# A change to a kernel

A Trainium2 kernel in raw Bass. Each change is traced through the code before it is run; then its result is given, and at the end why.

## The inputs

From the reference program:

~~~python
D_MODEL = 1024
BATCH = 1
SEQ = 512
DEPTH = 2
DEC_BATCH = 8
DEC_SEQ = 4
PAST_LEN = 2048
PAGE_SIZE = 128
N_MIXERS = 2
N_ATTN_LAYERS = (DEPTH + 1) // 2
N_CONV_LAYERS = DEPTH // 2
HEAD_DIM = 64
N_HEADS = D_MODEL // HEAD_DIM
N_KV_HEADS = 4
GQA_GROUP = N_HEADS // N_KV_HEADS
WINDOW = 128
BLOCK = WINDOW
WIN_BUF = min(WINDOW, PAST_LEN)
CONV_WIDTH = 31
D_CONV = D_MODEL
N_GROUPS = 4
EXPERTS_PER_GROUP = 8
N_EXPERTS = N_GROUPS * EXPERTS_PER_GROUP
TOP_K_IN_GROUP = 2
D_EXPERT = D_MODEL // 4
EPS = 1e-6
NEG_INF = -1e30
kernel_name = 'hybrid_swa_sink_conformer_hmoe_step'
_drawn_inputs = setup_inputs
def setup_inputs(seed: int = 0) -> dict:
    key = jax.random.key(seed)
    ks = jax.random.split(key, 32)
    f32 = jnp.float32
    def nrm(k, shape, scale):
        return jax.random.normal(k, shape, f32) * scale
    qkv_out = (N_HEADS + 2 * N_KV_HEADS) * HEAD_DIM
    return {
        'x_prompt': nrm(ks[0], (BATCH, SEQ, D_MODEL), 1.0),
        'x_sample': nrm(ks[1], (DEC_BATCH, DEC_SEQ, D_MODEL), 1.0),
        'cache_k': nrm(ks[2], (N_ATTN_LAYERS, DEC_BATCH, WIN_BUF, N_KV_HEADS, HEAD_DIM), 1.0),
        'cache_v': nrm(ks[3], (N_ATTN_LAYERS, DEC_BATCH, WIN_BUF, N_KV_HEADS, HEAD_DIM), 1.0),
        'state_conv': nrm(ks[4], (N_CONV_LAYERS, DEC_BATCH, CONV_WIDTH - 1, D_CONV), 1.0),
        'w_qkv': nrm(ks[5], (N_ATTN_LAYERS, D_MODEL, qkv_out), D_MODEL ** -0.5),
        'w_o': nrm(ks[6], (N_ATTN_LAYERS, N_HEADS * HEAD_DIM, D_MODEL), (N_HEADS * HEAD_DIM) ** -0.5),
        'attn_sinks': nrm(ks[7], (N_ATTN_LAYERS, N_HEADS), 0.5),
        'w_pw1': nrm(ks[8], (N_CONV_LAYERS, D_MODEL, 2 * D_CONV), D_MODEL ** -0.5),
        'b_pw1': nrm(ks[9], (N_CONV_LAYERS, 2 * D_CONV), 0.02),
        'w_dw': nrm(ks[10], (N_CONV_LAYERS, CONV_WIDTH, D_CONV), CONV_WIDTH ** -0.5),
        'b_dw': nrm(ks[11], (N_CONV_LAYERS, D_CONV), 0.02),
        'conv_ln_g': 1.0 + nrm(ks[12], (N_CONV_LAYERS, D_CONV), 0.02),
        'conv_ln_b': nrm(ks[13], (N_CONV_LAYERS, D_CONV), 0.02),
        'w_pw2': nrm(ks[14], (N_CONV_LAYERS, D_CONV, D_MODEL), D_CONV ** -0.5),
        'b_pw2': nrm(ks[15], (N_CONV_LAYERS, D_MODEL), 0.02),
        'norm_mix_g': 1.0 + nrm(ks[16], (DEPTH, D_MODEL), 0.02),
        'norm_ffn_g': 1.0 + nrm(ks[17], (DEPTH, D_MODEL), 0.02),
        'w_group_router': nrm(ks[18], (DEPTH, D_MODEL, N_GROUPS), D_MODEL ** -0.5),
        'b_group_router': nrm(ks[19], (DEPTH, N_GROUPS), 0.01),
        'w_expert_router': nrm(ks[20], (DEPTH, D_MODEL, N_EXPERTS), D_MODEL ** -0.5),
        'b_expert_router': nrm(ks[21], (DEPTH, N_EXPERTS), 0.01),
        'w_gate': nrm(ks[22], (DEPTH, N_EXPERTS, D_MODEL, D_EXPERT), D_MODEL ** -0.5),
        'w_up': nrm(ks[23], (DEPTH, N_EXPERTS, D_MODEL, D_EXPERT), D_MODEL ** -0.5),
        'w_down': nrm(ks[24], (DEPTH, N_EXPERTS, D_EXPERT, D_MODEL), D_EXPERT ** -0.5),
        'final_norm_g': 1.0 + nrm(ks[25], (D_MODEL,), 0.02),
    }
def setup_inputs(seed=0):
    import zlib
    import numpy as np
    out = dict(_drawn_inputs(seed))
    spreads = {}
    factors = {}
    for name, (base, spread) in spreads.items():
        noise = np.random.default_rng([zlib.crc32(name.encode()), seed]).standard_normal(out[name].shape)
        drawn = base * np.exp(spread * noise) if base else spread * noise
        out[name] = jnp.asarray(drawn.astype(out[name].dtype))
    for name, factor in factors.items():
        out[name] = (out[name] * factor).astype(out[name].dtype)
    return out
~~~

## The kernel

This version passes the check below. Parts that the changes do not touch are left out, as marked.

~~~python
from contextlib import ExitStack
import numpy as np
import concourse.bass as bass
from concourse import mybir
from concourse.alu_op_type import AluOpType as ALU
F32 = mybir.dt.float32
F32R = mybir.dt.float32r
I32 = mybir.dt.int32
U32 = mybir.dt.uint32
ACT = mybir.ActivationFunctionType
AX_X = mybir.AxisListType.X
ds = bass.ds
P = 128
D = 1024
KT = D // P
NP, NB, NQ = 512, 8, 4
NS = NB * NQ
T = NP + NS
TH = T // 2
NT = 5
H, HKV, DH = 16, 4, 64
G4 = H // HKV
WIN = 128
# ... lines 24 to 27 left out
NG, EG, NE = 4, 8, 32
NR = NG + NE
F = 256
CAP = 64
HALF = D // 2
NCH = NE + 1
CHUNKS = -(-T // CAP)
PAIRS = 2 * T
# ... lines 36 to 39 left out
RING = 5
# ... lines 41 to 45 left out
def rows_of(t):
    return P if t < 4 else NS
class Steps:
    def __init__(self, eng, sem, start=0):
        self.eng, self.sem, self.start, self.n = eng, sem, start, 0
    def wait_before_last(self):
        self.eng.wait_ge(self.sem, self.start + self.n - 1)
    def done(self, ins):
        ins.then_inc(self.sem, 1)
        self.n += 1
    def wait(self):
        self.eng.wait_ge(self.sem, self.start + self.n)
    def link(self, ins):
        self.done(ins)
        self.wait()
def after(eng, sem, n):
    if not (isinstance(n, int) and n <= 0):
        eng.wait_ge(sem, n)
def settle(eng, sem):
    eng.sem_inc(sem, 1)
def hybrid_step(nc, x_prompt, x_sample, cache_k, cache_v, state_conv, w_qkv, w_o, attn_sinks,
# ... lines 67 to 74 left out
    def sem(name):
        in_use.append(nc.alloc_semaphore(name))
        return in_use[-1]
# ... lines 78 to 81 left out
    with ctx:
        ps = ctx.enter_context(nc.psum_tensor("ps", [P, 8, 512], F32))
        x_T = sb("x_T", [P, KT, T])
        at = {}
# ... lines 86 to 88 left out
        ring = sb("ring", [P, 3, 6144])
# ... lines 90 to 95 left out
        areaC = sb("areaC", [P, KT * T])
        at["S"] = nc.sbuf_base
        areaS = sb("areaS", [P, 5120])
        ident = sb("ident", [P, P])
        ones = sb("ones", [P, P])
        before = sb("before", [P, P])
        slot_no = sb("slot_no", [P, CAP])
# ... lines 103 to 111 left out
        pair_rows = nc.dram_tensor("pair_rows", [PAIRS, D], F32, kind="Internal").ap()
# ... lines 113 to 129 left out
        NK = WIN + NS
# ... lines 131 to 134 left out
        half = lambda a: a.rearrange("p (c t) -> p c t", c=2)
        x_prompt2 = x_prompt.rearrange("b t d -> (b t) d")
        x_sample2 = x_sample.rearrange("b t d -> (b t) d")
        slot = lambda s: (ring[:, s, 0:4096], ring[:, s, 4096:6144]) if s < 3 else \
            (areaA[:, 0:4096], wring[:, :, :, :].rearrange("p a k n -> p (a k n)")) if s == 3 else (h_flat[:, 0:4096], areaS[:, 3072:5120])
        ring_gate = lambda s: slot(s)[0][:, 0:2048].rearrange("p (k f) -> p k f", f=F)
        ring_up = lambda s: slot(s)[0][:, 2048:4096].rearrange("p (k f) -> p k f", f=F)
# ... lines 142 to 145 left out
        def first_columns(sp, name, w, at, landed=None):
# ... lines 147 to 160 left out
        def attention_stage():
# ... lines 162 to 222 left out
            probs_turned, probs_kept, mixed = sem("probs_turned"), sem("probs_kept"), sem("mixed")
# ... lines 224 to 226 left out
            s_mixed, s_normed = sem("sample_mixed"), sem("sample_normed")
# ... lines 228 to 233 stand in the diff
            v_bank = lambda t: ps[:, 2 + t // 2, (t % 2) * 256:(t % 2 + 1) * 256] if t < 4 else ps[0:NS, 7, 256:512]
# ... lines 235 to 265 left out
            with nc.Block() as block:
                @block.sync
                def _(sp):
# ... lines 269 to 302 left out
                    sp.dma_start(b_rows[:, 0:NG], b_group_router[0:1, :].to_broadcast([P, NG])).then_inc(route_landed[0], 16)
                    sp.dma_start(b_rows[:, NG:NR], b_expert_router[0:1, :].to_broadcast([P, NE])).then_inc(route_landed[0], 16)
# ... lines 305 to 310 stand in the diff
                        load_down(sp, 0, s, s)
                    for s in range(2):
                        sp.wait_ge(projected[s], NW // 2)
# ... lines 314 to 319 stand in the diff
                    c.done(gp.memset(ident[:, :], 0.0))
# ... lines 321 to 459 left out
                    def turn(j, n):
                        pe.wait_ge(normed, 4 * j + n + 1)
                        after(pe, probs_kept, 4 * j + n - 1)
                        for a in range(2):
                            for c in halves_of(n):
                                mm = pe.transpose(turned_bank(n)[:, a, c, :], probs[:, j % 2, n, a, c * P:(c + 1) * P], ident[:, :])
                        mm.then_inc(probs_turned, 1)
# ... lines 467 to 929 left out
        def conv_stage():
# ... lines 931 to 959 left out
            VEC_OPS = CW - VEC_FIRST
# ... lines 961 to 1281 left out
                def gpsimd(self, gp):
                    for k in range(0, KT, 2):
                        cols.x_low(gp, c_T, k)
# ... lines 1285 to 1324 left out
                    def turn(n):
                        for s in range(2):
                            pe.wait_ge(added[s], n)
                            cols.multiply(pe, s, n)
                            sums(2 * n + s - 2, s, isinstance(n, int) and n == 1 and s == 0, False)
# ... lines 1330 to 1367 left out
                    def add(n, last):
                        for s in range(2):
                            v.wait_ge(cols.projected[s], n + 1)
                            xs = half(x_T[:, ds(2 * n + s, 1), :].rearrange("p k t -> p (k t)"))
                            off = chan[:, ds(2 * n + s, 1), V_BPW2:V_BPW2 + 1].rearrange("p k n -> p (k n)")
                            v.scalar_tensor_tensor(xs, ps[:, 2 * s:2 * s + 2, 0:TH], off, xs,
                                                   ALU.add, ALU.add).then_inc(added[s], 1)
                            if not last:
                                cols.low(v, s, n + 1)
# ... lines 1377 to 1423 left out
        picked = [part(NT * NE).rearrange("p (t e) -> p t e", t=NT) for _ in range(2)]
# ... lines 1425 to 1427 left out
        hot = part(NT * NE).rearrange("p (t e) -> p t e", t=NT)
        match = part(2 * NT * CAP).rearrange("p (c s) -> p c s", s=CAP)
        far, tok_of, pair_of = part(NE), part(NCH), part(NCH)
        pair_no, rank, rank_next, weight = part(2 * NT), part(2 * NT), part(2 * NT), part(2 * NT)
        g_top, g_sum, e_top, e_next, tie = part(NT), part(NT), part(NT), part(NT), part(NT)
        g_exp, g_hot, g_rev = part(NT * NG).rearrange("p (t g) -> p t g", t=NT), part(NT * NG).rearrange("p (t g) -> p t g", t=NT), part(NE)
        counts, over, fullest_hot, most, spill, fullest = part(NE), part(2 * NE), part(NE), part(1), part(1), part(1)
        spill_int, order_int = part(1).bitcast(I32), part(NE).bitcast(I32)
        tok_seq, pair_seq = part(NCH), part(NCH)
# ... lines 1437 to 1443 stand in the diff
        gateup = v_rows
# ... lines 1445 to 1449 left out
        def half_row_numbers(v, steps, number, n, at):
            fars, pairs, toks = far[:, 0:n], pair_of[:, at:at + n], tok_of[:, at:at + n]
            steps.link(v.tensor_scalar(fars, number, 0.0, FAR, ALU.is_equal, ALU.mult))
            steps.link(v.scalar_tensor_tensor(pairs, number, -1.0, fars, ALU.add, ALU.add))
            steps.link(v.tensor_scalar(fars, pairs, float(T), -float(T), ALU.is_ge, ALU.mult))
            steps.link(v.tensor_tensor(toks, pairs, fars, ALU.add))
            steps.link(v.tensor_scalar(toks, toks, 2.0, half_col, ALU.mult, ALU.add))
# ... lines 1457 to 1466 stand in the diff
                for a in range(2):
                    mm = pe.matmul(table(bank)[a * CAP:(a + 1) * CAP, :], match[:, c, :], tagged[c // NT][:, c % NT, :],
                                   start=(c == 0), stop=(c == 2 * NT - 1))
            mm.then_inc(table_made, 1)
        def route_stage(l, finished=()):
# ... lines 1472 to 1487 left out
            with nc.Block() as block:
# ... lines 1489 to 1525 left out
                    def turn(t):
                        r, b = rows_of(t), h_banks[t % 3]
                        if t == 1:
                            pe.wait_ge(inverted, 3)
                        if t >= 3:
                            pe.wait_ge(h_scaled, t - 2)
                        for k in range(KT):
                            mm = pe.transpose(ps[0:r, b + k // 4, (k % 4) * P:(k % 4 + 1) * P],
                                              h_T[:, k, t * P:t * P + r], ident[:, :])
                        mm.then_inc(turned, 1)
# ... lines 1536 to 1571 left out
                def _(v):
# ... lines 1573 to 1627 left out
                    for c in range(2):
# ... lines 1629 to 1635 stand in the diff
                self.e, self.s, self.q, self.odd = e, e % RING, e // RING, e % 2
                self.position = FULL if e == AGAIN else e - (e > AGAIN)
                self.ws, self.wq = self.position % RING, self.position // RING
            def shift(self, d):
# ... lines 1640 to 1662 stand in the diff
                    first_columns(sp, "pw1", w_pw1[0], (0, D))
                def scalar(self, act):
# ... lines 1665 to 1709 stand in the diff
                        r = rows_of(t)
# ... lines 1711 to 1744 stand in the diff
                                             bias=eps_col[0:r]).then_inc(rooted, 1)
                def vector(self, v):
                    def add_up(i):
# ... lines 1748 to 1762 stand in the diff
                    v.wait_ge(final_gain_landed, 16)
# ... lines 1764 to 1769 left out
        def expert_stage(l):
# ... lines 1771 to 1789 left out
            def spill_of(eng):
                eng.wait_ge(fullest_ready, 1)
                return eng.value_load(spill_int[0:1, 0:1], min_val=0, max_val=2 * NE)
            def turn_rows(pe, s, odd):
                for j in range(4):
                    mm = pe.transpose(ps[:, odd, j * P:(j + 1) * P], rows_in[:, s, j * P:(j + 1) * P], ident[:, :])
                return mm
            def gate_and_up(pe, s, odd, ws, halves_landed=None):
                for k in range(KT):
                    if halves_landed and k % (KT // 2) == 0:
                        pe.wait_ge(halves_landed[k // (KT // 2)], 32)
                    rows = rows_T[:, s, k % 4, (k // 4) * CAP:(k // 4 + 1) * CAP]
                    pe.matmul(ps[0:CAP, 2 + odd, 0:F], rows, ring_gate(ws)[:, k, :], start=(k == 0), stop=(k == KT - 1))
                    mm = pe.matmul(ps[CAP:P, 2 + odd, 0:F], rows, ring_up(ws)[:, k, :], start=(k == 0), stop=(k == KT - 1))
                return mm
            turned_hid = ps[:, 4, 0:2 * P].rearrange("p (k a r) -> p k a r", k=2, a=2)
            def turn_hidden(pe, s):
                by_part = gateup[:, s, :].rearrange("p (f k) -> p k f", k=2)
# ... lines 1808 to 1810 left out
            def down(pe, s, odd, ws):
                for k in range(2):
                    for c in range(2):
                        mm = pe.matmul(ps[c * CAP:(c + 1) * CAP, 5 + odd, :], hid_T[:, s, k, :],
                                       ring_down(ws)[:, k, c * HALF:(c + 1) * HALF], start=(k == 0), stop=(k == 1))
                return mm
            def keep_turned(s, odd):
                return nc.scalar.activation(rows_T[:, s].rearrange("p j r -> p (j r)"), ps[:, odd, :], ACT.Copy)
            def keep_gateup(s, odd):
                return nc.scalar.activation(gateup[:, s, :], ps[:, 2 + odd, 0:F], ACT.Copy)
            def silu_gate(s):
                return nc.scalar.activation(gated[:, s], turned_hid[:, :, 0, :], ACT.Silu)
            def times_up(v, s):
# ... lines 1824 to 1829 stand in the diff
                settle(gp, pool_settled)
                return gp.indirect_dma_start(rows_in[:, s, :], None, h_half_rows, bass.IndirectOffsetOnAxis(idx[:, s:s + 1], 0),
                                             bounds_check=2 * T - 1, oob_is_err=False)
            def scatter(gp, s):
# ... lines 1834 to 1844 stand in the diff
                    if l == 1:
                        sp.dma_start(final_gain, final_norm_g.rearrange("(a n) -> a n", a=1).to_broadcast([P, D])).then_inc(final_gain_landed, 16)
                    def load(position, expert):
                        before = position - RING
# ... lines 1849 to 1852 left out
                        else:
                            for a in range(2):
                                ks = slice(a * KT // 2, (a + 1) * KT // 2)
                                for dst, w in ((ring_gate, w_gate), (ring_up, w_up)):
                                    src = w[l, ds(expert, 1)].rearrange("e (p k) f -> p (e k) f", p=P)[:, ks, :]
                                    sp.dma_start(dst(position % RING)[:, ks, :], src).then_inc(last_half_landed[a], 16)
                        sp.wait_ge(down_done, free + 1)
                        load_down(sp, l, expert, position % RING)
# ... lines 1861 to 1869 stand in the diff
                    def fetch(x):
# ... lines 1871 to 1875 left out
                    def store(x):
                        after(gp, scattered[x.s], 16 * x.q)
                        fill_idx(gp, x.s, x.e, pair_ready, pair_of if x.e < RING else pair_seq, RING)
                        gp.wait_ge(pair_ready, x.e + 1)
                        gp.wait_ge(out_kept, x.e + 1)
                        scatter(gp, x.s).then_inc(scattered[x.s], 16)
# ... lines 1882 to 1890 left out
                    for e in range(NCH):
# ... lines 1892 to 1895 left out
                        if e == FULL - 1:
                            gp.tensor_copy(idx[:, 2 * RING:2 * RING + 1], reload_no).then_inc(reload_ready, 1)
                            gp.wait_ge(gateup_done, FULL + 1)
                            gp.wait_ge(reload_ready, 1)
                            reload(slot(FULL % RING)[0][:, 0:2048], w_gate, gateup_again)
                            reload(slot(FULL % RING)[0][:, 2048:4096], w_up, gateup_again)
# ... lines 1902 to 1913 stand in the diff
                        pe.wait_ge(gathered[x.s], 16 * x.q + 16)
                        after(pe, turned_kept, x.e - 1)
                        turn_rows(pe, x.s, x.odd).then_inc(turned, 1)
# ... lines 1917 to 1920 left out
                    def out(x):
                        pe.wait_ge(hid_kept, x.e + 1)
                        if x.e == AGAIN:
                            pe.wait_ge(down_again, 16)
                        else:
                            pe.wait_ge(down_landed[l][x.ws], 16 * x.wq + 16)
                        after(pe, out_kept, x.e - 1)
                        down(pe, x.s, x.odd, x.ws).then_inc(down_done, 1)
                    def step(x, first, final):
                        if not final:
# ... lines 1931 to 1936 stand in the diff
                        elif not final:
                            pe.wait_ge(gateup_landed[l][x.ws], 32 * x.wq + 32)
                        after(pe, gateup_kept, x.e - 1)
# ... lines 1940 to 1946 stand in the diff
# ... lines 1947 to 1951 left out
                def _(act):
# ... lines 1953 to 1956 left out
                    def hidden(x):
                        act.wait_ge(hid_turned, x.e + 1)
                        after(act, hid_kept, x.e - RING + 1)
                        silu_gate(x.s).then_inc(silued, 1)
                    def step(x, first, final):
                        if not final:
# ... lines 1963 to 1974 stand in the diff
                def _(v):
                    def out(x):
                        v.wait_ge(down_done, x.e + 1)
                        after(v, scattered[x.s], 16 * x.q)
                        keep_out(v, x.s, x.odd).then_inc(out_kept, 1)
                    def hidden(x):
                        v.wait_ge(silued, x.e + 1)
                        after(v, down_done, x.e - RING + 1)
                        times_up(v, x.s).then_inc(hid_kept, 1)
                    def step(x, first, final):
# ... lines 1985 to 1990 stand in the diff
# ... lines 1991 to 2031 left out
                    spilled = everywhere(v, step)
# ... lines 2033 to 2036 left out
# ... lines 2037 to 2046 stand in the diff
                        with eng.Fori(0, CHUNKS - 1) as j:
                            if before_round:
# ... lines 2049 to 2060 stand in the diff
                        fill_idx(gp, 0, e, o["idx_ready"], tok_of, 0)
# ... lines 2062 to 2064 left out
                        gp.wait_ge(o["out_kept"], n + 1)
# ... lines 2066 to 2075 stand in the diff
                        pe.wait_ge(o["turned_kept"], n + 1)
                        pe.wait_ge(o["landed"], 48 * n + 48)
                        gate_and_up(pe, 0, 0, 0).then_inc(o["gateup_done"], 1)
# ... lines 2079 to 2093 left out
                def vector(self, v, spilled):
                    def table_of(j):
# ... lines 2096 to 2102 stand in the diff
                        times_up(v, 0).then_inc(o["hid_kept"], 1)
                        v.wait_ge(o["down_done"], n + 1)
                        keep_out(v, 0, 0).then_inc(o["out_kept"], 1)
# ... lines 2106 to 2142 left out
~~~

## The check

Each version is built for the chip and then run in the instruction-level simulator with its race detector on. The run must end, and the outputs must be finite and agree with the reference within bounds. A version can fail by a data race, a semaphore race, a deadlock, NaN or inf, wrong values, a read of memory that it has not written, or a refusal by the build. The simulator fills memory that was never written with NaN and refuses most reads of bytes that still belong to an earlier tile.

## Change 1, to the kernel above

~~~diff
--- before.py
+++ after.py
@@ -228,6 +228,7 @@
             s_o_turned, s_o_kept, s_o_high, s_o_ready = sem("sample_o_turned"), sem("sample_o_kept"), sem("sample_o_high"), sem("sample_o_ready")
             added = [sem(f"w_o_added{s}") for s in range(2)]
             x_squared, summed = sem("w_o_squared"), sem("w_o_summed")
+            pairs_filled = sem("pairs_filled")
             gateup_landed[0] = [nc.alloc_semaphore(f"gateup_landed0{s}") for s in range(RING)]
             down_landed[0] = [nc.alloc_semaphore(f"down_landed0{s}") for s in range(RING)]
             route_landed[0], route_scaled[0] = nc.alloc_semaphore("route_weights_landed0"), nc.alloc_semaphore("route_weights_scaled0")
@@ -305,6 +306,12 @@
                     for i in range(6, NW):
                         sp.wait_ge(w_ready[i % 2], i // 2)
                         load_weights(sp, i)
+                        if i < 10:
+                            c, a = (i - 6) // 2, (i - 6) % 2
+                            sp.dma_start(pair_rows[c * T + a * NP // 2:c * T + (a + 1) * NP // 2, :],
+                                         x_prompt2[a * NP // 2:(a + 1) * NP // 2, :]).then_inc(pairs_filled, 16)
+                            if a:
+                                sp.dma_start(pair_rows[c * T + NP:(c + 1) * T, :], x_sample2).then_inc(pairs_filled, 16)
                     sp.wait_ge(s_mixed, 1)
                     for s in range(2):
                         load_gateup(sp, 0, s, s)
@@ -314,6 +321,7 @@
                     load_gateup(sp, 0, 2, 2)
                     load_down(sp, 0, 2, 2)
                     sp.wait_ge(kv_stored, 16 * (4 + 2 * NB))
+                    sp.wait_ge(pairs_filled, 16 * 6)
                 @block.gpsimd
                 def _(gp):
                     c = Steps(gp, const_step)
@@ -1437,7 +1445,8 @@
         swap_hot, swapped, order, expert_no, picked_no = part(NE), part(1), part(NE), part(NE), part(NE)
         moved, kept, shift_no, reload_no = part(2), part(2), part(1), part(1)
         assert off[0] <= 3072, off[0]
-        final_gain, final_gain_landed = areaC[:, 3 * D:4 * D], nc.alloc_semaphore("final_gain_landed")
+        late_T = areaC[:, 2560:2560 + T]
+        final_gain, final_gain_landed = areaC[:, 2560 + T:2560 + T + D], nc.alloc_semaphore("final_gain_landed")
         rows_in = areaC[:, 0:RING * HALF].rearrange("p (s n) -> p s n", s=RING)
         rows_T = areaB[:, 0:2560].rearrange("p (s j r) -> p s j r", s=RING, j=4)
         rows_out = areaB[:, 2560:5120].rearrange("p (s n) -> p s n", s=RING)
@@ -1457,10 +1466,10 @@
             steps.link(v.tensor_scalar(pairs, pairs, 2.0, half_col, ALU.mult, ALU.add))
         TABLE_STEPS = 6
         table = lambda bank: ps[:, bank, 256:256 + NE]
-        def make_table(v, steps, match_ready, table_made, n):
+        def make_table(v, steps, match_ready, table_made, n, bank):
             match_slots(v, rank, match_ready)
             v.wait_ge(table_made, n + 1)
-            half_row_numbers(v, steps, table(3), NE, 0)
+            half_row_numbers(v, steps, table(bank), NE, 0)
         def table_matmuls(pe, match_ready, j, table_made, bank):
             for c in range(2 * NT):
                 pe.wait_ge(match_ready, 2 * NT * j + c + 1)
@@ -1629,7 +1638,7 @@
                         s.link(v.tensor_tensor(hot, picked[c], ranks, ALU.mult))
                         s.link(v.tensor_reduce(rank[:, c * NT:(c + 1) * NT], hot, AX_X, ALU.add))
                     s.link(v.tensor_copy(counts, count_cols))
-                    make_table(v, s, match_ready, table_made, 0)
+                    make_table(v, s, match_ready, table_made, 0, 3)
         FULL, AGAIN = 18, 20
         class Tile:
             def __init__(self, e):
@@ -1640,23 +1649,26 @@
                 return Tile(self.e + d)
         tile_of = lambda position: position + (position >= AGAIN)
         flat = ring[:, :, :].rearrange("p s n -> p (s n)")
-        pairs = flat[:, 0:NT * 2 * D].rearrange("p (t c n) -> p t c n", t=NT, c=2)
+        pair = lambda t: ring[:, 0 if t < 3 else 2, (t % 3) * 2 * D:(t % 3 + 1) * 2 * D].rearrange("p (c n) -> p c n", c=2)
         pairs_landed = {}
         def load_pairs(sp, l):
             by_choice = pair_rows.rearrange("(c t) n -> t c n", c=2)
             for t in ORDER:
                 r = rows_of(t)
-                sp.dma_start(pairs[0:r, t], by_choice[t * P:t * P + r]).then_inc(pairs_landed[l][t], 16)
+                sp.dma_start(pair(t)[0:r], by_choice[t * P:t * P + r]).then_inc(pairs_landed[l][t], 16)
         ORDER = (NT - 1,) + tuple(range(NT - 1))
-        x_rows = flat[:, NT * 2 * D:NT * 3 * D].rearrange("p (t n) -> p t n", t=NT)
         diag = areaB[:, 0:NT * P].rearrange("p (t n) -> p t n", t=NT)
         square = areaC[:, D:2 * D]
         ssq, rstd_cols = small[:, 140:145], small[:, 145:150]
-        banks = lambda i: ps[:, 2 * (i % 4):2 * (i % 4) + 2, :]
-        def to_stream(l, out_kept):
+        bank_pairs = (ps[:, 1:4:2, :], ps[:, 6:8, :], ps[:, 0:3:2, :], ps[:, 4:6, :])
+        def to_stream(l, out_kept, late_rows, late_kept):
             landed = pairs_landed[l]
             first_scaled, mixed = sem("first_scaled"), sem("pairs_mixed")
             turned, added = sem("mixed_turned"), sem("mixed_added")
+            late_made, late_added = sem("late_made"), sem("late_added")
+            banks = lambda i: bank_pairs[i % 2]
+            late_banks = lambda j: bank_pairs[2 + j % 2][:, :, 0:TH]
+            LATE_KS = (0, 4, 1, 5, 2, 6, 3, 7)
             class Mix:
                 def sync(self, sp):
                     sp.dma_start(state_rows, state_conv[0].rearrange("(i b) r n -> (b r) i n", i=2)).then_inc(state_landed, 16)
@@ -1665,45 +1677,81 @@
                     for i, t in enumerate(ORDER):
                         r = rows_of(t)
                         act.wait_ge(landed[t], 16)
-                        nc.scalar.activation(x_rows[0:r, t, :], pairs[0:r, t, 0, :], ACT.Copy,
+                        nc.scalar.activation(pair(t)[0:r, 0, :], pair(t)[0:r, 0, :], ACT.Copy,
                                              scale=weight[0:r, t:t + 1]).then_inc(first_scaled, 1)
+                def before_last(self, pe):
+                    pass
                 def tensor(self, pe):
-                    pe.wait_ge(out_kept, NCH)
-                    for i, t in enumerate(ORDER):
+                    def turn(i):
+                        t = ORDER[i]
                         r = rows_of(t)
                         pe.wait_ge(mixed, i + 1)
-                        if i >= 4:
-                            pe.wait_ge(added, i - 3)
+                        if i >= 2:
+                            pe.wait_ge(added, i - 1)
                         for k in range(KT):
                             mm = pe.transpose(banks(i)[:, k // 4, (k % 4) * P:(k % 4) * P + r],
-                                              x_rows[0:r, t, k * P:(k + 1) * P], ident[0:r, 0:r])
+                                              pair(t)[0:r, 0, k * P:(k + 1) * P], ident[0:r, 0:r])
                         mm.then_inc(turned, 1)
+                    def late(j):
+                        k = LATE_KS[j]
+                        at = slice(k // 4 * CAP, (k // 4 + 1) * CAP)
+                        after(pe, late_added, j - 1)
+                        for c in range(2):
+                            mm = pe.matmul(late_banks(j)[:, c, :], late_rows[at, (k % 4) * P:(k % 4 + 1) * P], late_T[at, c * TH:(c + 1) * TH],
+                                           start=True, stop=True)
+                        mm.then_inc(late_made, 1)
+                    pe.wait_ge(late_kept, 2)
+                    pe.wait_ge(out_kept, NCH)
+                    turn(0)
+                    for j in range(4):
+                        late(j)
+                    turn(1)
+                    for j in range(4, KT):
+                        late(j)
+                    for i in range(2, NT):
+                        turn(i)
                 def vector(self, v):
                     def mix(i):
                         t = ORDER[i]
                         r = rows_of(t)
                         v.wait_ge(first_scaled, i + 1)
-                        v.scalar_tensor_tensor(x_rows[0:r, t, :], pairs[0:r, t, 1, :], weight[0:r, NT + t:NT + t + 1],
-                                               x_rows[0:r, t, :], ALU.mult, ALU.add).then_inc(mixed, 1)
+                        v.scalar_tensor_tensor(pair(t)[0:r, 0, :], pair(t)[0:r, 1, :], weight[0:r, NT + t:NT + t + 1],
+                                               pair(t)[0:r, 0, :], ALU.mult, ALU.add).then_inc(mixed, 1)
                     def add(i):
                         t = ORDER[i]
                         r = rows_of(t)
                         v.wait_ge(turned, i + 1)
-                        xs = x_T[:, :, t * P:t * P + r]
-                        v.tensor_tensor(xs, banks(i).rearrange("p c (k t) -> p (c k) t", t=P)[:, :, 0:r],
+                        xs = x_T[:, :, t * P:t * P + r].rearrange("p (c k) t -> p c k t", c=2)
+                        v.tensor_tensor(xs, banks(i).rearrange("p c (k t) -> p c k t", t=P)[:, :, :, 0:r],
                                         xs, ALU.add).then_inc(added, 1)
-                    for i in range(NT):
+                    def add_late(j):
+                        v.wait_ge(late_made, j + 1)
+                        xs = half(x_T[:, LATE_KS[j], :])
+                        v.tensor_tensor(xs, late_banks(j), xs, ALU.add).then_inc(late_added, 1)
+                    mix(0)
+                    for j in range(4):
+                        add_late(j)
+                    mix(1)
+                    v.wait_ge(late_added, 4)
+                    add(0)
+                    for j in range(4, KT):
+                        add_late(j)
+                    v.wait_ge(late_added, KT)
+                    mix(2)
+                    add(1)
+                    for i in range(3, NT):
                         mix(i)
-                        if i >= 1:
-                            add(i - 1)
+                        add(i - 1)
                     add(NT - 1)
                     v.wait_ge(added, NT)
             return Mix()
-        def to_outputs(l, out_kept):
+        def to_outputs(l, out_kept, late_rows, late_kept):
             landed = pairs_landed[l]
             diag_ready, turned, summed = sem("weights_diag_ready"), sem("x_rows_turned"), sem("final_summed")
             squared, rooted, inverted = sem("final_squared"), sem("final_rooted"), sem("final_inverted")
             y_ready, y_stored = sem("y_ready"), sem("y_stored")
+            banks = lambda i: bank_pairs[i % 4]
+            half_rows = lambda a: a.rearrange("p (c n) -> p c n", c=2)
             class Finish:
                 def sync(self, sp):
                     for i, t in enumerate(ORDER):
@@ -1711,34 +1759,41 @@
                         dst = y_prompt.rearrange("b t d -> (b t) d")[t * P:(t + 1) * P, :] if t < 4 \
                             else y_sample.rearrange("b t d -> (b t) d")
                         sp.wait_ge(y_ready, i + 1)
-                        sp.dma_start(dst, pairs[0:r, t, 1, :]).then_inc(y_stored, 16)
+                        sp.dma_start(dst, pair(t)[0:r, 1, :]).then_inc(y_stored, 16)
                     sp.wait_ge(y_stored, 16 * NT)
+                def turn_x(self, pe, i):
+                    t = ORDER[i]
+                    r = rows_of(t)
+                    for k in range(KT):
+                        pe.matmul(banks(i)[0:r, k // 4, (k % 4) * P:(k % 4 + 1) * P],
+                                  x_T[:, k, t * P:t * P + r], ident[:, :], start=(k % 4 == 0), stop=False)
+                def before_last(self, pe):
+                    self.turn_x(pe, 0)
+                    pe.wait_ge(out_kept, NCH - 1)
+                    self.turn_x(pe, 1)
                 def tensor(self, pe):
-                    def turn_x(i):
-                        t = ORDER[i]
-                        r = rows_of(t)
-                        for k in range(KT):
-                            pe.matmul(banks(i)[0:r, k // 4, (k % 4) * P:(k % 4 + 1) * P],
-                                      x_T[:, k, t * P:t * P + r], ident[:, :], start=(k % 4 == 0), stop=False)
+                    pe.wait_ge(late_kept, 2)
                     pe.wait_ge(out_kept, NCH)
-                    for i in range(4):
-                        turn_x(i)
                     for i, t in enumerate(ORDER):
                         r = rows_of(t)
+                        if i >= 4:
+                            pe.wait_ge(summed, i - 3)
+                        if i >= 2:
+                            self.turn_x(pe, i)
+                        for c in range(2):
+                            at = slice(c * CAP, (c + 1) * CAP)
+                            pe.matmul(banks(i)[0:r, c, :], late_T[at, t * P:t * P + r], late_rows[at, :], start=False, stop=False)
                         pe.wait_ge(landed[t], 16)
                         pe.wait_ge(diag_ready, i + 1)
                         for c in range(2):
-                            mm = pe.matmul(banks(i)[0:r, c, :], diag[0:r, t, 0:r], pairs[0:r, t, 0, c * 512:(c + 1) * 512],
+                            mm = pe.matmul(banks(i)[0:r, c, :], diag[0:r, t, 0:r], pair(t)[0:r, 0, c * 512:(c + 1) * 512],
                                            start=False, stop=True)
                         mm.then_inc(turned, 1)
-                        if i + 4 < NT:
-                            pe.wait_ge(summed, i + 1)
-                            turn_x(i + 4)
                 def scalar(self, act):
                     for i, t in enumerate(ORDER):
                         r = rows_of(t)
                         act.wait_ge(summed, i + 1)
-                        nc.scalar.activation(square[0:r, :], x_rows[0:r, t, :], ACT.Square,
+                        nc.scalar.activation(square[0:r, :], pair(t)[0:r, 0, :], ACT.Square,
                                              accum_out=ssq[0:r, t:t + 1]).then_inc(squared, 1)
                         act.wait_ge(squared, i + 1)
                         nc.scalar.activation(rstd_cols[0:r, t:t + 1], ssq[0:r, t:t + 1], ACT.Sqrt, scale=1.0 / D,
@@ -1748,15 +1803,15 @@
                         t = ORDER[i]
                         r = rows_of(t)
                         v.wait_ge(turned, i + 1)
-                        v.scalar_tensor_tensor(x_rows[0:r, t, :], pairs[0:r, t, 1, :], weight[0:r, NT + t:NT + t + 1],
-                                               banks(i)[0:r].rearrange("p c n -> p (c n)"), ALU.mult, ALU.add).then_inc(summed, 1)
+                        v.scalar_tensor_tensor(half_rows(pair(t)[0:r, 0, :]), half_rows(pair(t)[0:r, 1, :]), weight[0:r, NT + t:NT + t + 1],
+                                               banks(i)[0:r], ALU.mult, ALU.add).then_inc(summed, 1)
                     def finish(i):
                         t = ORDER[i]
                         r = rows_of(t)
                         v.wait_ge(rooted, i + 1)
                         v.reciprocal(rstd_cols[0:r, t:t + 1], rstd_cols[0:r, t:t + 1]).then_inc(inverted, 1)
                         v.wait_ge(inverted, i + 1)
-                        v.scalar_tensor_tensor(pairs[0:r, t, 1, :], x_rows[0:r, t, :], rstd_cols[0:r, t:t + 1], final_gain[0:r, :],
+                        v.scalar_tensor_tensor(pair(t)[0:r, 1, :], pair(t)[0:r, 0, :], rstd_cols[0:r, t:t + 1], final_gain[0:r, :],
                                                ALU.mult, ALU.mult).then_inc(y_ready, 1)
                     for t in ORDER:
                         v.tensor_scalar(diag[:, t, :], ident[:, :], weight[:, t:t + 1], None, ALU.mult).then_inc(diag_ready, 1)
@@ -1824,6 +1879,13 @@
                 return v.tensor_tensor(hid_T[:, s], gated[:, s], turned_hid[:, :, 1, :], ALU.mult)
             def keep_out(v, s, odd):
                 return v.tensor_copy(rows_out[:, s, :], ps[:, 5 + odd, :])
+            def turn_late(pe, ts):
+                pe.wait_ge(late_step, LATE_STEPS)
+                after(pe, late_kept, ts[0] // 4)
+                for t in ts:
+                    twice = match[0:rows_of(t), 2 * t:2 * t + 2, :].rearrange("p a s -> p (a s)")
+                    mm = pe.transpose(ps[:, 7, (t % 4) * P:(t % 4) * P + rows_of(t)], twice, ident[0:rows_of(t), 0:rows_of(t)])
+                return mm
             def fill_idx(gp, s, e, sem_, of, at):
                 gp.tensor_copy(idx[:, at + s:at + s + 1], of[:, ds(e, 1)]).then_inc(sem_, 1)
             def gather(gp, s):
@@ -1834,11 +1896,13 @@
                 settle(gp, pool_settled)
                 return gp.indirect_dma_start(pair_half_rows, bass.IndirectOffsetOnAxis(idx[:, RING + s:RING + 1 + s], 0), rows_out[:, s, :],
                                              None, bounds_check=2 * PAIRS - 1, oob_is_err=False)
+            pairs_landed[l] = [sem(f"pairs_landed{l}{t}") for t in range(NT)]
             more = overflow(l, turn_rows, gate_and_up, turn_hidden, down, keep_turned, keep_gateup, silu_gate, times_up, keep_out,
                             fill_idx, gather, scatter)
-            pairs_landed[l] = [sem(f"pairs_landed{l}{t}") for t in range(NT)]
-            rows_complete = sem(f"pair_rows_complete{l}")
-            combine = (to_stream, to_outputs)[l](l, out_kept)
+            early_rows_stored = sem(f"early_rows_stored{l}")
+            late_step, late_turned, late_kept = sem(f"late_step{l}"), sem(f"late_turned{l}"), sem(f"late_kept{l}")
+            LATE_DVE, LATE_PE, LATE_ACT, LATE_STEPS = 10, (12, 14), (13, 15), 20
+            combine = (to_stream, to_outputs)[l](l, out_kept, rows_out[:, last % RING, :], late_kept)
             with nc.Block() as block:
                 @block.sync
                 def _(sp):
@@ -1861,9 +1925,10 @@
                     sp.wait_ge(fullest_ready, 1)
                     for e in range(RING, NE):
                         load(e, sp.value_load(order_int[0:1, e:e + 1], min_val=0, max_val=NE - 1))
+                    sp.wait_ge(down_done, last)
+                    sp.wait_ge(early_rows_stored, 1)
+                    load_pairs(sp, l)
                     more.sync(sp, spill_of(sp))
-                    sp.wait_ge(rows_complete, 1)
-                    load_pairs(sp, l)
                     combine.sync(sp)
                 @block.gpsimd
                 def _(gp):
@@ -1902,12 +1967,12 @@
                         if e == FULL:
                             gp.wait_ge(down_done, FULL + 1)
                             reload(slot(FULL % RING)[1], w_down, down_again)
-                        store(Tile(e))
-                    spilled = spill_of(gp)
+                        if e < last:
+                            store(Tile(e))
                     for s in range(RING):
-                        gp.wait_ge(scattered[s], 16 * len(range(s, NCH, RING)))
-                    more.gpsimd(gp, spilled)
-                    gp.sem_inc(rows_complete, 1)
+                        gp.wait_ge(scattered[s], 16 * len(range(s, last, RING)))
+                    gp.sem_inc(early_rows_stored, 1)
+                    more.gpsimd(gp, spill_of(gp))
                 @block.tensor
                 def _(pe):
                     def turn(x):
@@ -1931,6 +1996,11 @@
                             turn(x.shift(1))
                         if not first:
                             hidden(x.shift(-1))
+                        if x.e in LATE_PE:
+                            turn_late(pe, (range(4), (4,))[LATE_PE.index(x.e)]).then_inc(late_turned, 1)
+                        if final:
+                            out(x.shift(-1))
+                            combine.before_last(pe)
                         pe.wait_ge(turned_kept, x.e + 1)
                         if x.e == AGAIN:
                             pe.wait_ge(gateup_again, 32)
@@ -1940,7 +2010,7 @@
                         gate_and_up(pe, x.s, x.odd, x.ws, last_half_landed if final else None).then_inc(gateup_done, 1)
                         if first:
                             table_matmuls(pe, next_match, 0, next_table, 7)
-                        else:
+                        elif not final:
                             out(x.shift(-1))
                     turn(Tile(0))
                     spilled = everywhere(pe, step)
@@ -1963,12 +2033,18 @@
                             turned_rows(x.shift(1))
                         if not first:
                             hidden(x.shift(-1))
+                        if x.e in LATE_ACT:
+                            a = LATE_ACT.index(x.e)
+                            at, n = ((0, NP), (NP, NS))[a]
+                            act.wait_ge(late_turned, a + 1)
+                            nc.scalar.activation(late_T[:, at:at + n], ps[:, 7, 0:n], ACT.Copy).then_inc(late_kept, 1)
                         act.wait_ge(gateup_done, x.e + 1)
                         after(act, hid_turned, x.e - RING + 1)
                         keep_gateup(x.s, x.odd).then_inc(gateup_kept, 1)
                     turned_rows(Tile(0))
                     spilled = everywhere(act, step)
                     hidden(Tile(last))
+                    act.wait_ge(late_step, LATE_STEPS)
                     more.scalar(act, spilled)
                     combine.scalar(act)
                 @block.vector
@@ -1985,6 +2061,26 @@
                         if not first:
                             hidden(x.shift(-1))
                             out(x.shift(-1))
+                        if x.e == LATE_DVE:
+                            weigh_late()
+                    def weigh_late():
+                        n = Steps(v, late_step)
+                        is_late, late_weight = fullest_hot, rank_next
+                        twice = match.rearrange("p (t a) s -> p t a s", a=2)
+                        n.link(v.tensor_scalar(is_late, expert_no, order[:, NE - 1:NE], None, ALU.is_equal))
+                        for c in range(2):
+                            n.link(v.tensor_tensor(hot, picked[c], is_late.unsqueeze(1).to_broadcast([P, NT, NE]), ALU.mult))
+                            n.link(v.tensor_reduce(late_weight[:, c * NT:(c + 1) * NT], hot, AX_X, ALU.add))
+                        n.link(v.scalar_tensor_tensor(late_weight, rank, float(CAP), late_weight, ALU.is_lt, ALU.mult))
+                        n.link(v.tensor_tensor(late_weight, late_weight, weight, ALU.mult))
+                        n.done(v.tensor_tensor(weight, weight, late_weight, ALU.subtract))
+                        for c in range(2 * NT):
+                            n.done(v.tensor_scalar(twice[:, c % NT, c // NT, :], slot_no[:, :], rank[:, c:c + 1], late_weight[:, c:c + 1],
+                                                   ALU.is_equal, ALU.mult))
+                        n.wait()
+                        n.link(v.tensor_tensor(twice[:, :, 0, :], twice[:, :, 0, :], twice[:, :, 1, :], ALU.add))
+                        n.done(v.tensor_copy(twice[:, :, 1, :], twice[:, :, 0, :]))
+                        assert n.n == LATE_STEPS
                     def next_rows():
                         n = Steps(v, next_step)
                         n.link(v.tensor_scalar(rank_next, rank, -float(CAP), None, ALU.add))
@@ -2037,10 +2133,10 @@
         def overflow(l, turn_rows, gate_and_up, turn_hidden, down, keep_turned, keep_gateup, silu_gate, times_up, keep_out,
                      fill_idx, gather, scatter):
             names = ("idle match_ready table_made table_ready table_step landed idx_ready gathered turned turned_kept gateup_done "
-                     "gateup_kept hid_turned silued hid_kept down_done out_kept scattered").split()
+                     "gateup_kept hid_turned silued hid_kept down_done out_kept scattered complete").split()
             o = {n: sem(f"more_{n}{l}") for n in names}
             class More:
-                def over(self, eng, spilled, body, before_round=None, before=None):
+                def over(self, eng, spilled, body, before_round=None, before=None, behind=None):
                     with eng.If(spilled > 1):
                         if before:
                             before()
@@ -2049,12 +2145,23 @@
                                 before_round(j)
                             with eng.Fori(0, NE) as e:
                                 body(e, NE * j + e, j)
+                        if behind:
+                            behind()
+                        else:
+                            for t in ORDER:
+                                eng.wait_ge(pairs_landed[l][t], 32)
                 def sync(self, sp, spilled):
+                    def before():
+                        for t in ORDER:
+                            sp.wait_ge(pairs_landed[l][t], 16)
+                    def behind():
+                        sp.wait_ge(o["complete"], 1)
+                        load_pairs(sp, l)
                     def body(e, n, j):
                         sp.wait_ge(o["idle"], n + 1)
                         for dst, src in ((ring_gate(0), w_gate), (ring_up(0), w_up), (ring_down(0), w_down)):
                             sp.dma_start(dst, rows_by_partition(src, l, e)).then_inc(o["landed"], 16)
-                    self.over(sp, spilled, body)
+                    self.over(sp, spilled, body, before=before, behind=behind)
                 def gpsimd(self, gp, spilled):
                     def body(e, n, j):
                         gp.wait_ge(o["table_ready"], j + 1)
@@ -2066,10 +2173,10 @@
                         scatter(gp, 0).then_inc(o["scattered"], 16)
                         gp.wait_ge(o["scattered"], 16 * n + 16)
                         gp.sem_inc(o["idle"], 1)
-                    self.over(gp, spilled, body, before=lambda: gp.sem_inc(o["idle"], 1))
+                    self.over(gp, spilled, body, before=lambda: gp.sem_inc(o["idle"], 1), behind=lambda: gp.sem_inc(o["complete"], 1))
                 def tensor(self, pe, spilled):
                     def table_of(j):
-                        table_matmuls(pe, o["match_ready"], j, o["table_made"], 3)
+                        table_matmuls(pe, o["match_ready"], j, o["table_made"], 4)
                     def body(e, n, j):
                         pe.wait_ge(o["gathered"], 16 * n + 16)
                         turn_rows(pe, 0, 0).then_inc(o["turned"], 1)
@@ -2096,7 +2203,7 @@
                         v.wait_ge(o["idle"], NE * j + 1)
                         s = Steps(v, o["table_step"], (TABLE_STEPS + 1) * j)
                         s.link(v.tensor_scalar(rank, rank, -float(CAP), None, ALU.add))
-                        make_table(v, s, o["match_ready"], o["table_made"], j)
+                        make_table(v, s, o["match_ready"], o["table_made"], j, 4)
                         v.sem_inc(o["table_ready"], 1)
                     def body(e, n, j):
                         v.wait_ge(o["silued"], n + 1)
~~~

### Trace

1. The hunks, in order.
- Attention stage: new semaphore `pairs_filled`; six DMAs fill DRAM `pair_rows`; one wait for 96.
- Areas: `late_T` at areaC 2560:3104, `final_gain` at 3104:4128.
- `make_table` takes a bank: 3 in routing, 4 in overflow.
- Pair tiles: `pair(t)` in ring slots 0 and 2; `x_rows` is gone; `bank_pairs` are (1,3), (6,7), (0,2), (4,5).
- `to_stream`: eight late matmul groups into x_T, with `late_made` and `late_added`.
- `to_outputs`: late rows accumulate in PSUM; `before_last` is added.
- Expert stage: `turn_late` (bank 7), `weigh_late`, `late_step`, `late_turned`, `late_kept`; pairs load before the last tile; the last tile is not scattered.
- Overflow: `complete`, `behind`, and a second pairs load.

2. Is every pair row written before the early load? i=6 gives c=0, rows 0:256. i=7 gives rows 256:512 and 512:544. i=8 and i=9 give 544:800, then 800:1056 and 1056:1088. That is six DMAs covering 1088 rows, and `sp.wait_ge(pairs_filled, 16 * 6)` closes it. The rows that the last expert no longer scatters are therefore finite, and their weight becomes zero.

3. Space in areaC: KT*T is 4352 columns. `rows_in` ends at 2560, `late_T` at 3104 and `final_gain` at 4128. They do not overlap. The placement of `state_rows` and of the first pw1 columns is in lines left out.

4. Ring slots at the early load: `sp.wait_ge(down_done, last)` with last = 32 (NCH is 33) covers tiles 0 to 31. Tile 32 has position 31, hence ws = 1. Pairs use `ring[:, 0 if t < 3 else 2, ...]`, with columns up to 6144 and 4096. Slot 1 is untouched. The scatters of tiles 0 to 31 are awaited by `scattered[s], 16 * len(range(s, last, RING))` before `early_rows_stored`. Tile 32's `keep_out` needs scattered[2] at 16*6 = 96; tiles 2, 7, ..., 27 give six. This closes.

5. `weigh_late` counts: 1 + 4 + 1 + 1 = 7 links, `weight` makes 8, ten slot writes make 18, the add 19, the copy 20. LATE_STEPS is 20. `n.wait()` stands before the add, and the link at 19 before the copy. Activation waits for `late_step` 20 before reading `weight`.

6. `turn_late`: PE at tile 12 waits for `late_step` 20, which Vector finishes at its tile 10. Activation at 13 raises `late_kept` to 1; PE at 14 waits for it and transposes t=4 as [32,128] into [128,32]; Activation at 15 copies. The waits form no cycle. Both partition halves of `late_T` hold the same weights, matching the two column halves of `late_rows` at partitions 0 and 64.

7. Could the moved `out(31)` deadlock? It needs `hid_kept` 32. Vector's `hidden(31)` follows Activation's `hidden(31)`, which runs before Activation waits for `gateup_done` 33. PE then waits in layer 1 for `out_kept` 32, which Vector gives after `down_done` 32. No circle.

8. `before_last` banks: (1,3) were tile 31's turn and gate banks, already copied out before `hidden(31)`; (6,7) follow `out_kept` 32. Tile 32 uses 0, 2, 4 and 5. Overflow uses 0, 2, 4 and 5, its table having moved to 4. The accumulators in 1, 3, 6 and 7 survive. Bank 7's last late copy is older than Activation work that PE has already awaited.

9. `to_outputs` later trips: i=2 uses (0,2) after `out_kept` 33; i=3 uses (4,5); i=4 waits for `summed` 1 and reuses (1,3). `half_rows` gives [r,2,512] on both sides. In place, `pair(t)` column block 0 is overwritten after `turned`, when its matmul is done. This closes.

10. `to_stream`, PE and Vector order. PE: turn(0), late 0 to 3, turn(1), late 4 to 7, turn(2) to turn(4). Vector: mix(0), add_late 0 to 3, mix(1), wait `late_added` 4, add(0), add_late 4 to 7, wait `late_added` 8, mix(2), add(1), and so on. late(2) waits for `late_added` 1, late(4) for 3; turn(2) waits for mixed 3 and added 1. All are reachable, so there is no hang.

11. Does each pair of overlapping x_T updates have a wait? add_late(0..3) write k = 0, 4, 1, 5, all 544 columns. add(0), with t = 4, reads and writes `x_T[:, :, t * P:t * P + r]`: all eight k, columns 512:544. `v.wait_ge(late_added, 4)` orders those two. `v.wait_ge(late_added, KT)` orders add_late(4..7) before add(1).

12. Between add(0) and add_late(4) stand the loop and its only wait, `v.wait_ge(late_made, j + 1)`, with j = 4, so 5. add_late(4) reads and writes `half(x_T[:, LATE_KS[4], :])`, k = 2, columns 0:544. Columns 512:544 of k = 2 were written by add(0) immediately before. Does `late_made` 5 imply add(0) is complete? PE issues late(4) after turn(1), which waits for mixed 2 only (mix(1) precedes add(0); i=1 has no `added` wait), and late(4) itself waits for `late_added` 3. PE first waits on `added` in turn(2), after late(7). So nothing carries add(0)'s completion back to Vector.

13. Does Vector's own order suffice? The Trainium skill's VectorE page says the drain does not make a same-engine read-after-write safe: the next instruction reading the tail of a tile just written can see stale columns, and it asks for a semaphore. The wait on `late_made` is sequencer work, not an intervening Vector operation, and can already be satisfied. The overlap is exactly the tail of the k = 2 row. add_late(5..7) overlap add(0) likewise, with k = 6, 3, 7.

14. Forecast: counts, slots, banks and deadlock chains close. The fault found is on the straight path of layer 0, with no overflow needed: add(0) and add_late(4) access the same x_T bytes on Vector with no semaphore between them. A race detector should report it before any value is compared.

Verdict before the run: it fails with a data race (chance of passing: 10 in 100).

### Result

The version failed with a data race.

~~~text
RaceCondition: Single-core race (core 0)
READ(x_T) without proper synchronization with prior op WRITE(x_T) which is DVE instruction #555, but this READ is only synchronized with DVE instructions through #554.
Prior Instruction I-6496 : DVE TensorTensor wait:S[mixed_turned]>=1 out=[dt.float32@x_T_set+512:[[4352, 128], [544, 8], [1, 32]]] in=[dt.float32@ps_set+512:[[4096, 128], [1024, 2], [128, 4], [1, 32]], dt.float32@x_T_set+512:[[4352, 128], [544, 8], [1, 32]]] op=AluOpType.add  update:S[mixed_added]++1
Current Instruction I-6498 : DVE TensorTensor wait:S[late_made]>=5 out=[dt.float32@x_T_set+1088:[[4352, 128], [1, 544]]] in=[dt.float32@ps_set:[[4096, 128], [1024, 2], [1, 272]], dt.float32@x_T_set+1088:[[4352, 128], [1, 544]]] op=AluOpType.add  update:S[late_added]++1
~~~

## Trying a fix

Steps 12 and 13 found it: I-6496, which waits for `mixed_turned` 1, is `add(0)`, the write on x_T columns 512:544; I-6498, at offset 1088 with `late_made` 5, is `add_late(4)` on k = 2. Vector needs `added` 1 between them, which also covers `add_late(5)` to `add_late(7)`.

~~~diff
--- before.py
+++ after.py
@@ -1735,4 +1735,5 @@
                     v.wait_ge(late_added, 4)
                     add(0)
+                    v.wait_ge(added, 1)
                     for j in range(4, KT):
                         add_late(j)
~~~

`add(0)` is the first to raise `added`, so the new wait for 1 holds Vector until its x_T write has landed. It depends only on `turned` 1, already awaited, so it adds no circle. The later adds use disjoint columns and follow `late_added` 8. The risk is a second fault that the first one hid: layer 1, the PSUM accumulation, or left-out placements, such as `state_rows` and the pw1 columns against `late_T`. Chance of passing: 77 in 100.

The patched version passed the check.

The pass confirms the forecast: the wait cures the fault and no second one showed in the check; the patched version was not run on a chip. By the printed code, `add(0)` could instead move below `v.wait_ge(late_added, KT)`, since `turn(2)` is the first to need `added`; that order was not run.

## Why change 1 failed

The checker's rule decides the case: issue order on Vector does not by itself synchronize a read with the write before it, so a wait must carry that write's completion or an explicit drain must stand between the two. Before the change, `to_stream` updated x_T only through `add(i)`, each on its own columns, so no such wait was needed.

Chip harm is unclear. The Trainium skill's VectorE page says program order does not protect a same-engine read-after-write, but its measured tile case is the writer's last ≈32 bf16 columns. Here the shared elements are 64 to 95 of 256 written, after 512 others are read.

The trace in hindsight. The forecast before the run was right; steps 12 and 13 decided it.

Two sentences of step 13 are true but show less than they suggest. "The overlap is exactly the tail of the k = 2 row" matches the row, not the page's case: the shared part is elements 64 to 95 of the 256 that `add(0)` writes. "add_late(5..7) overlap add(0) likewise": the overlap is real, but the missing wait extends to j = 5 only. `late(5)` needs `late_added` 4, reached before `add(0)`; `late(6)` needs 5, given by `add_late(4)`, issued after it.

Step 2's six DMAs assume that `NW` is at least 10, which is left out.

To carry over. When a change interleaves two series of in-place updates on one Vector queue, intersect their slices at each switch and where they overlap, check that the wait between them cannot be met before the previous writer completes. The wait may count that writer's own increment, or an increment of another engine that has itself waited for that one or for one on a later compute instruction of the same queue, as `late_made` 7 does here through `late_added` 5.
